# A change to a kernel

A Trainium2 kernel in Tile. Each change is traced through the code before it is run; then its result is given, and at the end why.

## The inputs

From the reference program:

~~~python
D_MODEL = 1024
BATCH = 1
SEQ = 1024
DEPTH = 1
CHUNK = 64
N_META = 16
D_MIX = D_MODEL
D_LRU = D_MIX // 2
D_ATT = D_MIX - D_LRU
N_ATT_HEADS = 4
ATT_VDIM = D_ATT // N_ATT_HEADS
ATT_QKDIM = ATT_VDIM // 2
D_QK = N_ATT_HEADS * 2 * ATT_QKDIM
ROT_DIM = ATT_QKDIM // 4
ROPE_THETA = 500000.0
N_LRU_BLOCKS = 8
LRU_BLOCK = D_LRU // N_LRU_BLOCKS
CONV_W = 4
LRU_C = 8.0
Q_BLOCK = 128
EPS = 1e-6
SUBLN_EPS = 1e-5
D_IN = 2 * D_QK + D_ATT + D_ATT + D_LRU + D_LRU
kernel_name = "hybrid_diffattn_rglru_meta_chunk_causal"
_first_inputs = setup_inputs
_narrow_inputs = setup_inputs
~~~

The reference program's inputs, by name, type and shape:

~~~text
x: float32 [1, 1024, 1024]
meta_tokens: float32 [16, 1024]
norm_w: float32 [1, 1024]
w_in: float32 [1, 1024, 3072]
conv_w: float32 [1, 4, 512]
conv_b: float32 [1, 512]
w_rgate: float32 [1, 8, 64, 64]
b_rgate: float32 [1, 512]
w_igate: float32 [1, 8, 64, 64]
b_igate: float32 [1, 512]
lru_L: float32 [1, 512]
lambda_q1: float32 [1, 64]
lambda_k1: float32 [1, 64]
lambda_q2: float32 [1, 64]
lambda_k2: float32 [1, 64]
subln_w: float32 [1, 128]
w_out: float32 [1, 1024, 1024]
final_norm_w: float32 [1024]
~~~

## The kernel

This version passes the check below.

~~~python
from contextlib import ExitStack
import numpy as np
import concourse.bass as bass
import concourse.tile as tile
from concourse import mybir
from concourse._compat import with_exitstack
F32 = mybir.dt.float32
F32R = mybir.dt.float32r
F16 = mybir.dt.float16
BF16 = mybir.dt.bfloat16
AF = mybir.ActivationFunctionType
OP = mybir.AluOpType
AX = mybir.AxisListType
P = 128
NM = 16
S = 1024
T = NM + S
D = 1024
KC = D // P
NT = S // P
NH = 4
NMAP = 8
NB = 4
LAM_INIT = 0.2
EPS = 1e-6
SUBLN_EPS = 1e-5
LOG2E = 1.4426950408889634
NEG = -3.0e38
G_XL, G_GL, G_Q, G_K, G_GA, G_V = range(6)
@with_exitstack
def hybrid_layer_kernel(ctx: ExitStack, tc: tile.TileContext, xT, x, metaT, meta, w6, nwT,
                        par, wg, lamv, subw, w_out, fnw, cosT, sinT, ident, sel, bmask, out):
    nc = tc.nc
    V, A, G, PE = nc.vector, nc.scalar, nc.gpsimd, nc.tensor
    dma = nc.sync.dma_start
    const = ctx.enter_context(tc.tile_pool(name="const", bufs=1))
    big = ctx.enter_context(tc.tile_pool(name="big", bufs=1))
    dram = ctx.enter_context(tc.tile_pool(name="dram", bufs=1, space=bass.MemoryType.DRAM))
    psS = ctx.enter_context(tc.tile_pool(name="psS", bufs=2, space=bass.MemoryType.PSUM))
    psM = ctx.enter_context(tc.tile_pool(name="psM", bufs=3, space=bass.MemoryType.PSUM))
    psO = ctx.enter_context(tc.tile_pool(name="psO", bufs=1, space=bass.MemoryType.PSUM))
    ctx.enter_context(tc.manual_schedule())
    BUFS = {"X": 16, "W": 10, "raw": 5, "work": 12, "K": 4, "V": 4}
    def slot(tag, shape, dt=F32, name=None):
        return big.tile(shape, dt, tag=tag, bufs=BUFS[tag], name=name or tag)
    def cst(shape, dt=F32, name=None):
        return const.tile(shape, dt, name=name)
    def bank(shape, dt=F32, name="psm"):
        return psM.tile(shape, dt, tag="M", name=name)
    def two_banks():
        return psS.tile([P, S], F32, tag="S", name="pss")
    bg = []
    credit = [0.0]
    def tick(us):
        credit[0] = min(credit[0] + us, 4.0)
        while bg and bg[0][0] <= credit[0]:
            c, f = bg.pop(0)
            credit[0] -= c
            if f is None:
                break
            f()
    def later(*items):
        bg.extend(items)
    def soon(*items):
        bg[0:0] = items
    CH = 1.3
    nw = cst([P, KC], name="nw")
    dma(nw, nwT)
    xs, wt = {}, {}
    f2 = {g: cst([P, KC], name=f"f2_{g}") for g in (G_Q, G_K, G_V)}
    ss = cst([P, NT + 1], name="ss")
    V.memset(ss, 1.0)
    def xk(hl, h, k):
        return xs[hl, h, k // 2][:, k % 2, :]
    def load_x(k, h):
        c = slice(h * 512, (h + 1) * 512)
        if k % 2 == 0:
            for hl in range(2):
                xs[hl, h, k // 2] = slot("X", [P, 2, 512], F32R, name="xs")
        r = slot("work", [P, 512], name="xraw")
        dma(r, xT[k * P:(k + 1) * P, c])
        hi, lo = xk(0, h, k), xk(1, h, k)
        A.activation(hi, r, AF.Copy, scale=nw[:, k:k + 1])
        V.scalar_tensor_tensor(lo, r, nw[:, k:k + 1], hi.bitcast(F32), op0=OP.mult, op1=OP.subtract)
    raws = {}
    def fetch_w(g, k):
        r = raws[g, k] = slot("raw", [P, 512], name="wraw")
        dma(r, w6[g, k * P:(k + 1) * P, :])
    def split_w(g, k):
        r = raws.pop((g, k))
        w = slot("W", [P, 2, 512], F32R, name="w")
        A.activation(w[:, 0, :], r, AF.Copy)
        if g in f2:
            A.activation(w[:, 1, :], r, AF.Square, scale=nw[:, k:k + 1], accum_out=f2[g][:, k:k + 1])
        V.tensor_tensor(w[:, 1, :], r, w[:, 0, :].bitcast(F32), op=OP.subtract)
        wt[g, k] = w
    def load_xt(t):
        n = P if t < NT else NM
        r = slot("work", [n, D], name="xt")
        dma(r, x[t * P:(t + 1) * P, :] if t < NT else meta)
        A.activation(r, r, AF.Square, accum_out=ss[:n, t:t + 1])
    def fm_step(ps, g, b, k, h):
        w = wt[g, k]
        c = slice(b * P, (b + 1) * P)
        PE.matmul(ps, w[:, 0, c], xk(0, h, k), start=(k == 0), stop=False)
        PE.matmul(ps, w[:, 0, c], xk(1, h, k), start=False, stop=False)
        PE.matmul(ps, w[:, 1, c], xk(0, h, k), start=False, stop=(k == KC - 1))
    def fm_block(g, b):
        ps = two_banks()
        for k in range(KC):
            for h in range(2):
                fm_step(ps[:, h * 512:(h + 1) * 512], g, b, k, h)
            yield ps
    def tm_step(ps, g, t, k):
        h, c = t // 4, slice(t % 4 * P, (t % 4 + 1) * P)
        w = wt[g, k]
        PE.matmul(ps, xk(0, h, k)[:, c], w[:, 0, :], start=(k == 0), stop=False)
        PE.matmul(ps, xk(1, h, k)[:, c], w[:, 0, :], start=False, stop=False)
        PE.matmul(ps, xk(0, h, k)[:, c], w[:, 1, :], start=False, stop=(k == KC - 1))
    def meta_mm(ps, g, k):
        PE.matmul(ps, xm[:, k, :], wt[g, k][:, 0, :], start=(k == 0), stop=False)
        PE.matmul(ps, xm[:, k, :], wt[g, k][:, 1, :], start=False, stop=(k == KC - 1))
    def meta_rows(ps):
        m = slot("raw", [2 * NM, 512], name="mrows")
        A.copy(m, ps)
        return m
    def meta_cols(m):
        ps = bank([P, 4, NM], name="psmc")
        for b in range(4):
            PE.matmul(ps[:, b, :], m[:, b * P:(b + 1) * P], sl[:, 0:NM], start=True, stop=True)
        mc = cst([P, 4, NM], name="mcol")
        V.tensor_copy(mc, ps)
        return mc
    def head_start(k):
        fetch_w(G_XL, k)
        split_w(G_XL, k)
        load_x(k, 0)
        load_x(k, 1)
    pxa, pxb = two_banks(), two_banks()
    px6, px7, px8 = (bank([P, 512], name="psx") for _ in range(3))
    px9 = psO.tile([P, 512], F32, tag="O", name="psx4")
    halves = [(pxa[:, 0:512], pxa[:, 512:]), (pxb[:, 0:512], pxb[:, 512:]), (px6, px7), (px8, px9)]
    for k in range(KC - 2):
        head_start(k)
        for h in range(2):
            for b in range(NB):
                fm_step(halves[b][h], G_XL, b, k, h)
        if k == 1:
            xm_raw = slot("raw", [P, KC, NM], name="xm_raw")
            dma(xm_raw, metaT)
            pr = cst([P, NB, 8], name="pr")
            dma(pr, par)
            lm = slot("raw", [P, 4, 64], name="lm")
            dma(lm, bass.AP(tensor=lamv.tensor, offset=lamv.offset, ap=[[0, P], [64, 4], [1, 64]]))
            sl = cst([32, P], name="sl")
            dma(sl, sel)
            sw8 = cst([P, 1], name="sw8")
            dma(sw8, subw)
        if k >= 2:
            load_xt(2 * k - 4)
            load_xt(2 * k - 3)
        if k == 3:
            xm = cst([P, KC, 2 * NM], F32R, name="xm")
            xmf = slot("raw", [P, KC, NM], name="xmf")
            V.tensor_tensor(xmf, xm_raw, nw.unsqueeze(2).to_broadcast([P, KC, NM]), op=OP.mult)
            V.tensor_copy(xm[:, :, 0:NM], xmf)
            V.tensor_tensor(xm[:, :, NM:], xmf, xm[:, :, 0:NM].bitcast(F32), op=OP.subtract)
            pw = cst([P, 16], name="pw")
            V.memset(pw, -0.5)
            two = cst([P, 16], name="two")
            V.memset(two, 2.0)
            e16 = cst([P, 1], name="e16")
            V.memset(e16, 2.0 ** -116)
            mone = cst([P, 1], name="mone")
            V.memset(mone, -1.0)
            V.tensor_scalar(sw8, sw8, 1.0 - LAM_INIT, None, op0=OP.mult)
            lp = slot("raw", [P, 2, 64], name="lp")
            V.tensor_tensor(lp, lm[:, 0:2, :], lm[:, 2:4, :], op=OP.mult)
            ld = cst([P, 2], name="ld")
            V.tensor_reduce(ld, lp, axis=AX.X, op=OP.add)
            V.tensor_scalar(ld, ld, LOG2E, None, op0=OP.mult)
            G.tensor_tensor(ld, two[:, 0:2], ld, op=OP.pow)
            nL = cst([P, NB], name="nL")
            V.tensor_scalar(nL, pr[:, :, 7], -1.0, None, op0=OP.mult)
            e = cst([P, NB], name="spe")
            V.tensor_tensor(e, nL, pr[:, :, 7], op=OP.min)
            V.tensor_scalar(e, e, LOG2E, None, op0=OP.mult)
            G.tensor_tensor(e, two[:, 0:NB], e, op=OP.pow)
    load_xt(NT)
    head_start(KC - 2)
    head_start(KC - 1)
    fetch_w(G_K, 0)
    fetch_w(G_K, 1)
    split_w(G_K, 0)
    fetch_w(G_K, 2)
    split_w(G_K, 1)
    fetch_w(G_K, 3)
    rstd = cst([P, NT + 1], name="rstd")
    V.tensor_scalar(ss, ss, 1.0 / D, EPS, op0=OP.mult, op1=OP.add)
    G.tensor_tensor(rstd, ss, pw[:, :NT + 1], op=OP.pow)
    r_d = dram.tile([1, T], F32, name="r_d")
    rt = r_d.tensor
    dma(bass.AP(tensor=rt, offset=r_d.offset, ap=[[1, NM], [1, 1]]), rstd[:NM, NT:NT + 1])
    dma(bass.AP(tensor=rt, offset=r_d.offset + NM, ap=[[1, P], [P, NT]]), rstd[:, 0:NT])
    Rb = slot("V", [P, T], name="Rb")
    dma(Rb, bass.AP(tensor=rt, offset=r_d.offset, ap=[[0, P], [1, T]]))
    def last_two(b):
        for k in (KC - 2, KC - 1):
            for h in range(2):
                fm_step(halves[b][h], G_XL, b, k, h)
    XL = [slot("work", [P, T], name="XL") for _ in range(NB)]
    def xl_evac(b):
        if b < 2:
            V.tensor_tensor(XL[b][:, NM:], (pxa, pxb)[b], Rb[:, NM:], op=OP.mult)
        else:
            for h in range(2):
                s = slice(NM + h * 512, NM + (h + 1) * 512)
                V.tensor_tensor(XL[b][:, s], halves[b][h], Rb[:, s], op=OP.mult)
    last_two(2)
    xl_evac(2)
    last_two(0)
    xl_evac(0)
    last_two(1)
    psmx = bank([2 * NM, 512], name="psmr")
    for k in range(6):
        meta_mm(psmx, G_XL, k)
    xl_evac(1)
    for k in range(2, 6):
        split_w(G_K, k)
        if k < 4:
            fetch_w(G_K, k + 2)
    last_two(3)
    for k in (6, 7):
        meta_mm(psmx, G_XL, k)
    mrx = meta_rows(psmx)
    xl_evac(3)
    for k in (6, 7):
        fetch_w(G_K, k)
        split_w(G_K, k)
    nlam = cst([P, 1], name="nlam")
    V.tensor_tensor(nlam, ld[:, 1:2], ld[:, 0:1], op=OP.subtract)
    V.tensor_scalar(nlam, nlam, -LAM_INIT, None, op0=OP.add)
    lnsw = cst([P, 1], name="lnsw")
    V.tensor_scalar(lnsw, nlam, -1.0, None, op0=OP.mult)
    V.tensor_tensor(lnsw, lnsw, nlam, op=OP.max)
    V.tensor_scalar(lnsw, lnsw, float(T), 1.0, op0=OP.mult, op1=OP.add)
    A.activation(lnsw, lnsw, AF.Ln)
    V.tensor_scalar(lnsw, lnsw, -1.0, 14.0 / LOG2E, op0=OP.mult, op1=OP.add)
    z = cst([P, NB], name="spz")
    V.tensor_scalar(z, e, 2.0, None, op0=OP.add)
    V.reciprocal(z, z)
    V.tensor_tensor(z, z, e, op=OP.mult)
    z2 = cst([P, NB], name="spz2")
    V.tensor_tensor(z2, z, z, op=OP.mult)
    sp4 = cst([P, NB], name="sp4")
    V.tensor_scalar(sp4, z2, 1.0 / 17, 1.0 / 15, op0=OP.mult, op1=OP.add)
    for c in (13, 11, 9, 7, 5, 3, 1):
        V.tensor_tensor(sp4, sp4, z2, op=OP.mult)
        V.tensor_scalar(sp4, sp4, 1.0 / c, None, op0=OP.add)
    V.scalar_tensor_tensor(sp4, sp4, 2.0, z, op0=OP.mult, op1=OP.mult)
    V.scalar_tensor_tensor(sp4, nL, 0.0, sp4, op0=OP.max, op1=OP.add)
    V.tensor_scalar(sp4, sp4, 4.0, None, op0=OP.mult)
    wgr = slot("V", [P, NB, 2, P], name="wgr")
    dma(wgr, wg)
    cosR = slot("K", [P, T], name="cosR")
    dma(cosR, cosT)
    sinR = slot("K", [P, T], name="sinR")
    dma(sinR, sinT)
    idf = cst([P, P], name="idf")
    dma(idf, ident)
    idh = cst([P, P], F16, name="idh")
    ones = cst([P, P], name="ones")
    V.memset(ones, 1.0)
    mask = cst([P, T], BF16, name="mask")
    def xl_meta():
        mc = meta_cols(mrx)
        for b in range(NB):
            V.tensor_tensor(XL[b][:, 0:NM], mc[:, b, :], Rb[:, 0:NM], op=OP.mult)
    sc = cst([P, 3], name="sc")
    isc = cst([P, 3], name="isc")
    def f16_scale(g):
        j = {G_Q: 0, G_K: 1, G_V: 2}[g]
        ps = bank([P, KC], name="psf")
        PE.matmul(ps, ones, f2[g], start=True, stop=True)
        f = cst([P, 1], name=f"f{g}")
        V.tensor_reduce(f, ps, axis=AX.X, op=OP.add)
        V.tensor_scalar(f, f, 2.0 ** -80, 2.0 ** -20, op0=OP.max, op1=OP.mult)
        G.tensor_tensor(sc[:, j:j + 1], f, pw[:, 0:1], op=OP.pow)
        V.reciprocal(isc[:, j:j + 1], sc[:, j:j + 1])
    lru_d = dram.tile([P, NB, 2, S], F32R, name="lru_d")
    L = [{} for _ in range(NB)]
    def lru_conv(b):
        xx = XL[b]
        def init():
            c = L[b]["c"] = slot("work", [P, T], name="xc")
            A.activation(c, xx, AF.Identity, scale=pr[:, b, 3:4], bias=pr[:, b, 4:5])
        def tap(j):
            c, o = L[b]["c"], 3 - j
            V.scalar_tensor_tensor(c[:, o:], xx[:, :T - o], pr[:, b, j:j + 1], c[:, o:],
                                   op0=OP.mult, op1=OP.add)
        later((0, init), (1.2, lambda: tap(2)), (1.2, lambda: tap(1)), (1.2, lambda: tap(0)))
    def lru_split(b):
        def hi():
            L[b]["ch"] = slot("K", [P, S], F32R, name="xch")
            L[b]["cl"] = slot("K", [P, S], F32R, name="xcl")
            A.copy(L[b]["ch"], L[b]["c"][:, NM:])
        def lo():
            V.tensor_tensor(L[b]["cl"], L[b]["c"][:, NM:], L[b]["ch"].bitcast(F32), op=OP.subtract)
        later((0, hi), (1.15, lo))
    def lru_gates(b):
        def gate(j, h):
            ch, cl = L[b]["ch"], L[b]["cl"]
            if h == 0:
                L[b]["ti"[j]] = slot("work", [P, T], name=f"gate{j}")
            r, bias = L[b]["ti"[j]], pr[:, b, 5 + j:6 + j]
            if h == 2:
                ps = bank([P, NM], name="psgm")
                PE.matmul(ps, wgr[:, b, j, :], L[b]["c"][:, 0:NM], start=True, stop=True)
                A.activation(r[:, 0:NM], ps, AF.Sigmoid, bias=bias)
                return
            ps = bank([P, 512], name="psg")
            s = slice(h * 512, (h + 1) * 512)
            PE.matmul(ps, wgh[:, b, j, :], ch[:, s], start=True, stop=False)
            PE.matmul(ps, wgh[:, b, j, :], cl[:, s], start=False, stop=False)
            PE.matmul(ps, wgl[:, b, j, :], ch[:, s], start=False, stop=True)
            A.activation(r[:, NM + h * 512:NM + (h + 1) * 512], ps, AF.Sigmoid, bias=bias)
        def tanh():
            t = L[b]["t"]
            A.activation(t, t, AF.Tanh, scale=sp4[:, b:b + 1])
            a = L[b]["a"] = slot("work", [P, T], name="a")
            A.activation(a, t, AF.Identity, bias=1.0)
        for j in range(2):
            for h in range(3):
                later((0, lambda j=j, h=h: gate(j, h)), (0, None))
        later((0, tanh))
    def lru_decay(b):
        def rec(q):
            s = slice(q * 208, (q + 1) * 208)
            V.reciprocal(L[b]["a"][:, s], L[b]["a"][:, s])
        def ic():
            V.tensor_tensor(L[b]["i"], L[b]["i"], L[b]["c"], op=OP.mult)
        later(*[(1.35, lambda q=q: rec(q)) for q in range(5)], (1.15, ic))
    def lru_scan(b):
        def root():
            A.activation(L[b]["t"], L[b]["t"], AF.Sqrt, scale=2.0 ** 116, bias=e16)
        def mult():
            t = L[b]["t"]
            V.scalar_tensor_tensor(t, t, 2.0 ** -57, L[b]["a"], op0=OP.mult, op1=OP.mult)
            A.activation(L[b]["a"], L[b]["a"], AF.Identity, scale=2.0, bias=mone)
        def drive():
            t, i = L[b]["t"], L[b]["i"]
            V.tensor_tensor(t[:, 1:], t[:, 1:], i[:, 1:], op=OP.mult)
            V.tensor_copy(t[:, 0:1], i[:, 0:1])
        def scan():
            V.tensor_tensor_scan(L[b]["i"], L[b]["a"], L[b]["t"], 0.0, op0=OP.mult, op1=OP.add)
        return [(0, root), (1.2, mult), (1.2, drive), (1.15, scan)]
    def gl_evac(b, ps):
        def scale():
            g = L[b]["g"] = slot("work", [P, S], name="gl")
            V.tensor_tensor(g, ps, Rb[:, NM:], op=OP.mult)
            sg = L[b]["s"] = slot("work", [P, S], name="gls")
            A.activation(sg, g, AF.Sigmoid)
        def silu():
            V.tensor_tensor(L[b]["g"], L[b]["g"], L[b]["s"], op=OP.mult)
        return [(1.13, scale)], [(1.13, silu)]
    def lru_out(b):
        def mul():
            g = L[b]["g"]
            V.tensor_tensor(g, g, L[b]["i"][:, NM:], op=OP.mult)
            yh = L[b]["yh"] = slot("work", [P, S], F32R, name="yh")
            A.copy(yh, g)
            nc.gpsimd.dma_start(lru_d[:, b, 0, :], yh)
        def lo():
            yl = slot("work", [P, S], F32R, name="yl")
            V.tensor_tensor(yl, L[b]["g"], L[b]["yh"].bitcast(F32), op=OP.subtract)
            nc.gpsimd.dma_start(lru_d[:, b, 1, :], yl)
        later((1.13, mul), (1.13, lo))
    qk_d = {G_Q: dram.tile([NMAP, P, S], F16, name="q_d"), G_K: dram.tile([NMAP, P, T], F16, name="k_d")}
    def qk_evac(g, b, ps):
        n0 = NM if g == G_Q else 0
        n = T - n0
        j = 0 if g == G_Q else 1
        d = qk_d[g]
        B = {}
        def rope0():
            B["f"], B["tmp"] = slot("work", [P, n], name="qk"), slot("work", [P, n], name="ropet")
            V.tensor_tensor(B["f"][:, NM - n0:], ps, cosR[:, NM:], op=OP.mult)
        def rope1(a):
            o, i = slice(a, a + 64), slice(64 - a, 128 - a)
            V.tensor_tensor(B["tmp"][o, NM - n0:], ps[i], sinR[i, NM:], op=OP.mult)
        def rope2():
            f, tmp = B["f"], B["tmp"]
            if g == G_K:
                m = kst["mc"]
                V.tensor_tensor(f[:, 0:NM], m[:, 0, :], cosR[:, 0:NM], op=OP.mult)
                for a in (0, 64):
                    o, i = slice(a, a + 64), slice(64 - a, 128 - a)
                    V.tensor_tensor(tmp[o, 0:NM], m[i, 0, :], sinR[i, 0:NM], op=OP.mult)
            V.tensor_tensor(f, f, tmp, op=OP.add)
        def scale():
            f = B["f"] = slot("work", [P, n], name="qk")
            V.tensor_tensor(f[:, NM - n0:], ps, Rb[:, NM:], op=OP.mult)
            if g == G_K:
                V.tensor_tensor(f[:, 0:NM], kst["mc"][:, b, :], Rb[:, 0:NM], op=OP.mult)
        def store(hl, o):
            if b == 0:
                for half in range(2):
                    nc.gpsimd.dma_start(d[:, hl * 64 + half * 8:hl * 64 + half * 8 + 8, :],
                                        o[half * 64:(half + 1) * 64, :])
            else:
                r0 = hl * 64 + 16 * b
                nc.gpsimd.dma_start(d[:, r0:r0 + 16, :], o)
        def hi():
            h = B["h"] = slot("work", [P, n], F16, name="f16h")
            A.activation(h, B["f"], AF.Copy, scale=sc[:, j:j + 1])
            store(0, h)
        def lo():
            o = slot("work", [P, n], F16, name="f16l")
            V.scalar_tensor_tensor(o, B["f"], sc[:, j:j + 1], B["h"], op0=OP.mult, op1=OP.subtract)
            store(1, o)
        if b == 0:
            first = [(1.15, rope0), (1.15, lambda: rope1(0)), (1.15, lambda: rope1(64))]
            if g == G_K:
                first.append((0.2, k_meta))
            first.append((1.15, rope2))
        else:
            first = [(1.15, scale)]
        return first + [(0, hi), (1.2, lo)]
    kst = {}
    def k_meta():
        ps = bank([P, 4, NM], name="psmc")
        m = kst["rows"]
        for b in range(4):
            PE.matmul(ps[:, b, :], m[:, b * P:(b + 1) * P], sl[:, 0:NM], start=True, stop=True)
        kst["mc"] = cst([P, 4, NM], name="mcol")
        V.tensor_copy(kst["mc"], ps)
    def tables():
        V.tensor_tensor(cosR, cosR, Rb, op=OP.mult)
        V.tensor_tensor(sinR, sinR, Rb, op=OP.mult)
    def gate_weights():
        nonlocal wgh, wgl
        wgh = slot("V", [P, NB, 2, P], F32R, name="wgh")
        wgl = slot("V", [P, NB, 2, P], F32R, name="wgl")
        A.copy(wgh, wgr)
        V.tensor_tensor(wgl, wgr, wgh.bitcast(F32), op=OP.subtract)
        V.tensor_copy(idh, idf)
    def masks():
        V.memset(mask, 0.0)
        V.memset(mask[0:64, T - 64:], NEG)
    def run_group(g, nxt, evac):
        plan = {}
        for k in range(KC):
            at = 16 + 5 + 2 * k if k < 2 else 24 + k - 2
            plan.setdefault(at, []).append((0.6, lambda k=k: split_w(nxt, k)))
            plan.setdefault(at - 3, []).append((0, lambda k=k: fetch_w(nxt, k)))
        n = 0
        for b in range(4):
            for ps in fm_block(g, b):
                soon(*plan.get(n, []))
                n += 1
                tick(CH)
            evac(b, ps)
    wgh = wgl = None
    later((0.6, xl_meta), (2.3, tables), (1.15, gate_weights))
    lru_conv(0)
    lru_split(0)
    lru_conv(1)
    lru_gates(0)
    later((0.6, masks))
    lru_split(1)
    lru_conv(2)
    lru_decay(0)
    lru_gates(1)
    lru_split(2)
    lru_conv(3)
    lru_decay(1)
    later(*lru_scan(0))
    later(*lru_scan(1))
    def k_evac(b, ps):
        if b == 0:
            f16_scale(G_K)
            psm = bank([2 * NM, 512], name="psmr")
            for k in range(KC):
                meta_mm(psm, G_K, k)
            kst["rows"] = meta_rows(psm)
        soon(*qk_evac(G_K, b, ps))
    run_group(G_K, G_GL, k_evac)
    def g_evac(b, ps):
        first, second = gl_evac(b, ps)
        soon(*first)
        bg[min(len(bg), 3):min(len(bg), 3)] = second
        if b == 0:
            lru_out(0)
            lru_gates(2)
            lru_split(3)
        if b == 1:
            lru_out(1)
            lru_decay(2)
            lru_gates(3)
            later(*lru_scan(2))
        if b == 2:
            lru_out(2)
            lru_decay(3)
            later(*lru_scan(3))
        if b == 3:
            lru_out(3)
    run_group(G_GL, G_Q, g_evac)
    def q_evac(b, ps):
        if b == 0:
            f16_scale(G_Q)
        soon(*qk_evac(G_Q, b, ps))
    run_group(G_Q, G_V, q_evac)
    K = []
    def load_k():
        for m in range(0, NMAP, 2):
            kt = slot("K", [P, 2, T], F16, name="kst")
            dma(kt, qk_d[G_K][m:m + 2].rearrange("m p t -> p m t"))
            K.extend([kt[:, 0, :], kt[:, 1, :]])
    esc = cst([P, 1], name="esc")
    nesc = cst([P, 1], name="nesc")
    rsv = cst([P, NT + 1], name="rsv")
    vt = {}
    def v_tile(t):
        ps = bank([P, 512], name="psv")
        for k in range(KC):
            tm_step(ps, G_V, t, k)
            if k % 2 and k < KC - 1:
                yield
        if t // 2 not in vt:
            vt[t // 2] = slot("V", [P, 2, 2, 512], F16, name="v")
        d = vt[t // 2]
        A.activation(d[:, t % 2, 0, :], ps, AF.Copy, scale=rsv[:, t:t + 1])
        V.scalar_tensor_tensor(d[:, t % 2, 1, :], ps, rsv[:, t:t + 1], d[:, t % 2, 0, :],
                               op0=OP.mult, op1=OP.subtract)
        yield
    ga_d = dram.tile([NT, P, 512], F32, name="ga_d")
    def ga_tile(t):
        ps = bank([P, 512], name="psga")
        for k in range(KC):
            tm_step(ps, G_GA, t, k)
            if k % 2 and k < KC - 1:
                yield
        g = slot("raw", [P, 512], name="ga")
        A.activation(g, ps, AF.Copy, scale=rstd[:, t:t + 1])
        nc.gpsimd.dma_start(ga_d[t], g)
        yield
    gates = {}
    def silu_gates(t):
        g = slot("W", [P, 2, NH, P], name="gate")
        sg = slot("W", [P, 2, NH, P], name="gsig")
        dma(g, ga_d[t - 1:t + 1].rearrange("t p (h d) -> p t h d", h=NH))
        A.activation(sg, g, AF.Sigmoid)
        V.tensor_tensor(g, g, sg, op=OP.mult)
        gates[t], gates[t - 1] = g[:, 1], g[:, 0]
    vm = cst([P, 2, 512], F16, name="vm")
    def v_meta():
        ps = bank([2 * NM, 512], name="psmr")
        for k in range(KC):
            meta_mm(ps, G_V, k)
            if k % 4 == 3:
                yield
        m = meta_rows(ps)
        bm = slot("raw", [P, 512], name="bm")
        dma(bm, bmask)
        yield
        ps1 = bank([P, 1], name="psvr")
        PE.matmul(ps1, sl[0:NM, :], rsv[0:NM, NT:NT + 1], start=True, stop=True)
        rr = cst([P, 1], name="rr")
        V.tensor_copy(rr, ps1)
        ps = bank([P, 512], name="psvm")
        PE.matmul(ps, sl, m, start=True, stop=True)
        V.scalar_tensor_tensor(bm, ps, rr, bm, op0=OP.mult, op1=OP.mult)
        V.tensor_copy(vm[:, 0, :], bm)
        V.tensor_tensor(vm[:, 1, :], bm, vm[:, 0, :], op=OP.subtract)
        yield
    QT = {}
    def load_q(i):
        q = slot("work", [P, 2, NMAP, P], F16, name="qt")
        c = slice(i * P, (i + 1) * P)
        d = qk_d[G_Q]
        dma(q[:, 0], d[:, :, c].rearrange("m p t -> p m t"))
        dma(q[0:64, 1], d[:, 64:128, c].rearrange("m p t -> p m t"))
        dma(q[64:128, 1], d[:, 0:64, c].rearrange("m p t -> p m t"))
        QT[i] = q
    st = {}
    order = [(i, h) for i in range(NT - 1, -1, -1) for h in range(NH)]
    def begin(i):
        n = NM + P * (i + 1)
        d = st[i] = dict(n=n, k0=NM if n > 1024 else 0,
                         sm=cst([P, 2, NH], name=f"sums{i}"), mx=cst([P, 2, NH], name=f"mx{i}"),
                         rec=cst([P, 2, NH], name=f"rec{i}"),
                         wm=const.tile([P, 2, NH, NM], F16, tag="wm", bufs=3, name="wm"),
                         e={}, w={}, wT={})
        if d["k0"]:
            pm = bank([P, NMAP, NM], name="pssm")
            q = QT[i]
            for m in range(NMAP):
                PE.matmul(pm[:, m, :], q[:, 0, m, :], K[m][:, 0:NM], start=True, stop=False)
                PE.matmul(pm[:, m, :], q[:, 1, m, :], K[m][:, 0:NM], start=False, stop=True)
            sme = cst([P, NMAP, NM], name="sme")
            V.tensor_copy(sme, pm)
            m2 = cst([P, NMAP], name="m2")
            V.tensor_reduce(m2, sme, axis=AX.X, op=OP.max)
            d["sme"], d["m2"] = sme, m2
    def scores(i, h, a):
        d = st[i]
        n, k0, q, m = d["n"], d["k0"], QT[i], 2 * h + a
        ps = two_banks()
        for s0 in range(0, n - k0, 512):
            s1 = min(s0 + 512, n - k0)
            PE.matmul(ps[:, s0:s1], q[:, 0, m, :], K[m][:, k0 + s0:k0 + s1], start=True, stop=False)
            PE.matmul(ps[:, s0:s1], q[:, 1, m, :], K[m][:, k0 + s0:k0 + s1], start=False, stop=True)
        e = slot("work", [P, T], name="e")
        mx = d["mx"][:, a, h:h + 1]
        V.tensor_tensor_reduce(out=e[:, k0:n], in0=ps[:, 0:n - k0], in1=mask[:, T - n + k0:],
                               op0=OP.add, op1=OP.max, scale=1.0, scalar=NEG, accum_out=mx)
        if k0:
            V.tensor_copy(e[:, 0:NM], d["sme"][:, m, :])
            V.tensor_tensor(mx, mx, d["m2"][:, m:m + 1], op=OP.max)
        V.tensor_scalar(mx, mx, nesc, lnsw, op0=OP.mult, op1=OP.add)
        A.activation(e[:, 0:n], e[:, 0:n], AF.Exp, scale=esc, bias=mx, accum_out=d["sm"][:, a, h:h + 1])
        d["e"][h, a] = e
    def combine(i, h):
        d = st[i]
        n = d["n"]
        e0, e1 = d["e"][h, 0], d["e"][h, 1]
        V.reciprocal(d["rec"][:, :, h], d["sm"][:, :, h])
        rat = d["mx"][:, 1, h:h + 1]
        V.scalar_tensor_tensor(rat, d["rec"][:, 1, h:h + 1], nlam, d["sm"][:, 0, h:h + 1],
                               op0=OP.mult, op1=OP.mult)
        V.scalar_tensor_tensor(e0[:, 0:n], e1[:, 0:n], rat, e0[:, 0:n], op0=OP.mult, op1=OP.add)
    def halve(i, h):
        d = st[i]
        n, e0 = d["n"], d["e"][h, 0]
        w = slot("work", [P, 2, T], F16, name="w16")
        V.tensor_copy(w[:, 0, 0:n], e0[:, 0:n])
        V.tensor_tensor(w[:, 1, 0:n], e0[:, 0:n], w[:, 0, 0:n], op=OP.subtract)
        G.tensor_copy(d["wm"][:, :, h, :], w[:, :, 0:NM])
        d["w"][h] = w
    def transposes(i, h, hl):
        d = st[i]
        w, nb = d["w"][h], i + 1
        if hl == 0:
            d["wT"][h] = slot("work", [P, 2, NT, P], F16, name="wT")
        pt = bank([P, 1024], F16, name="pt")
        for b in range(nb):
            PE.transpose(pt[:, b * P:(b + 1) * P], w[:, hl, NM + b * P:NM + (b + 1) * P], idh)
        A.copy(d["wT"][h][:, hl].rearrange("p b q -> p (b q)")[:, 0:nb * P], pt[:, 0:nb * P])
    def weighted(i, h):
        d = st[i]
        nb = i + 1
        if h == 0:
            d["O"] = psO.tile([P, 512], F32, tag="O", name="O")
        O, wT = d["O"], d["wT"][h]
        c = slice(h * P, (h + 1) * P)
        for b in range(nb):
            v = vt[b // 2]
            PE.matmul(O[:, c], wT[:, 0, b, :], v[:, b % 2, 0, c], start=(b == 0 and h == 0), stop=False)
            PE.matmul(O[:, c], wT[:, 0, b, :], v[:, b % 2, 1, c], start=False, stop=False)
            PE.matmul(O[:, c], wT[:, 1, b, :], v[:, b % 2, 0, c], start=False, stop=False)
    def meta_t(i):
        d = st[i]
        pt = bank([P, P], F16, name="ptm")
        PE.transpose(pt, d["wm"].rearrange("p a h k -> p (a h k)"), idh)
        d["mT"] = const.tile([P, P], F16, tag="mT", bufs=2, name="mT")
        A.copy(d["mT"], pt)
    def meta_weighted(i):
        d = st[i]
        O, mT = d["O"], d["mT"]
        PE.matmul(O, mT, vm[:, 0, :], start=False, stop=False)
        PE.matmul(O, mT, vm[:, 1, :], start=False, stop=True)
    def finish(i):
        d = st[i]
        O = d["O"]
        r0 = d["rec"][:, 0, :]
        V.tensor_scalar(r0, r0, isc[:, 2:3], None, op0=OP.mult)
        o = slot("raw", [P, NH, P], name="o")
        A.copy(o.rearrange("p h d -> p (h d)"), O)
        so = d["sm"][:, 0, :]
        sq = const.tile([P, P], F32, tag="sq", bufs=1, name="sq")
        for h in range(NH):
            A.activation(sq, o[:, h, :], AF.Square, scale=r0[:, h:h + 1], accum_out=so[:, h:h + 1])
        V.tensor_scalar(so, so, 1.0 / P, SUBLN_EPS, op0=OP.mult, op1=OP.add)
        G.tensor_tensor(so, so, pw[:, 0:NH], op=OP.pow)
        d["o"] = o
    def gate_o(i):
        d = st[i]
        o, r0, g = d["o"], d["rec"][:, 0, :], gates[i]
        V.tensor_tensor(r0, r0, d["sm"][:, 0, :], op=OP.mult)
        for h in range(NH):
            V.scalar_tensor_tensor(o[:, h, :], o[:, h, :], r0[:, h:h + 1], g[:, h, :],
                                   op0=OP.mult, op1=OP.mult)
    def o_t(i):
        d = st[i]
        pa = bank([P, NH, P], name="pa")
        for h in range(NH):
            PE.transpose(pa[:, h, :], d["o"][:, h, :], idf)
        at = slot("W", [P, 2, NH, P], F32R, name="at")
        A.copy(at[:, 0], pa)
        V.tensor_tensor(at[:, 1], pa, at[:, 0].bitcast(F32), op=OP.subtract)
        d["at"] = at
    wo = {}
    def load_wo(k):
        r = slot("W", [P, D], name="woraw")
        dma(r, w_out[k * P:(k + 1) * P, :])
        h = slot("X", [P, D], F32R, name="woh")
        l = slot("X", [P, D], F32R, name="wol")
        wo[k] = (h, l)
        if k < NH:
            A.activation(h, r, AF.Copy, scale=sw8)
            V.scalar_tensor_tensor(l, r, sw8, h.bitcast(F32), op0=OP.mult, op1=OP.subtract)
        else:
            A.copy(h, r)
            V.tensor_tensor(l, r, h.bitcast(F32), op=OP.subtract)
    fn = []
    s2 = cst([P, NT, 2], name="s2")
    V.memset(s2, 0.0)
    def proj_loads(i):
        d = st[i]
        d["lr"] = slot("W", [P, NB, 2, P], F32R, name="lr")
        nc.gpsimd.dma_start(d["lr"], lru_d[:, :, :, i * P:(i + 1) * P])
        d["xr"] = slot("W", [P, D], name="xres")
        dma(d["xr"], x[i * P:(i + 1) * P, :])
    def out_proj(i):
        d = st[i]
        at, lr, xr = d["at"], d["lr"], d["xr"]
        for hf in range(2):
            s = slice(hf * 512, (hf + 1) * 512)
            ps = bank([P, 512], name="pso")
            for n, k in enumerate(list(range(NH, KC)) + list(range(NH))):
                if k < NH:
                    lh, ll = at[:, 0, k, :], at[:, 1, k, :]
                else:
                    lh, ll = lr[:, k - NH, 0, :], lr[:, k - NH, 1, :]
                wh, wl = wo[k]
                PE.matmul(ps, lh, wh[:, s], start=(n == 0), stop=False)
                PE.matmul(ps, ll, wh[:, s], start=False, stop=False)
                PE.matmul(ps, lh, wl[:, s], start=False, stop=(n == KC - 1))
                if n % 2 and n < KC - 1:
                    yield
            V.tensor_tensor(xr[:, s], xr[:, s], ps, op=OP.add)
            A.activation(ps, xr[:, s], AF.Square, accum_out=s2[:, i, hf:hf + 1])
            if hf == 0:
                yield
        t = s2[:, i, 0:1]
        V.tensor_tensor(t, t, s2[:, i, 1:2], op=OP.add)
        V.tensor_scalar(t, t, 1.0 / D, EPS, op0=OP.mult, op1=OP.add)
        G.tensor_tensor(t, t, pw[:, 0:1], op=OP.pow)
        for hf in range(2):
            s = slice(hf * 512, (hf + 1) * 512)
            V.scalar_tensor_tensor(xr[:, s], xr[:, s], t, fn[hf], op0=OP.mult, op1=OP.mult)
            dma(out[i * P:(i + 1) * P, s], xr[:, s])
        yield
    fill = []
    def run_fill(n):
        while n > 0 and fill:
            try:
                next(fill[0])
                tick(CH)
                n -= 1
            except StopIteration:
                fill.pop(0)
    def scales():
        f16_scale(G_V)
        V.tensor_tensor(esc, isc[:, 0:1], isc[:, 1:2], op=OP.mult)
        V.tensor_scalar(esc, esc, 0.125, None, op0=OP.mult)
        V.tensor_scalar(nesc, esc, -1.0, None, op0=OP.mult)
        V.tensor_scalar(rsv, rstd, sc[:, 2:3], None, op0=OP.mult)
    def ga_split(k):
        split_w(G_GA, k)
        if k < 6:
            fetch_w(G_GA, k + 2)
    def last_v(t):
        fetch_w(G_GA, 0)
        fetch_w(G_GA, 1)
        n = 0
        for _ in v_tile(t):
            yield
            for k in (2 * n, 2 * n + 1):
                soon((0.6, lambda k=k: ga_split(k)))
            n += 1
    for t in range(NT - 1):
        fill.append(v_tile(t))
    fill.append(v_meta())
    fill.append(last_v(NT - 1))
    for t in range(NT - 1, -1, -1):
        fill.append(ga_tile(t))
    run_fill(2)
    load_k()
    scales()
    run_fill(3)
    load_q(NT - 1)
    run_fill(5)
    NS = len(order)
    PF = [9, 8, 9] + [5] * 5 + [4] * 3 + [3] * 40
    PROJ = 11
    ready, gated = [], []
    for s in range(NS + 8):
        n = PF[s]
        f1, f2_, f3 = (n + 2) // 3, (n + 1) // 3, n // 3
        cur = order[s] if s < NS else None
        com = order[s - 1] if 0 <= s - 1 < NS else None
        tra = order[s - 2] if 0 <= s - 2 < NS else None
        wei = order[s - 3] if 0 <= s - 3 < NS else None
        if s == PROJ:
            for k in (0, 1, 2, 3):
                load_wo(k)
            for hf in range(2):
                fn.append(slot("raw", [P, 512], name="fn"))
                dma(fn[hf], bass.AP(tensor=fnw.tensor, offset=fnw.offset + hf * 512, ap=[[0, P], [1, 512]]))
        if cur:
            i, h = cur
            if h == 0:
                begin(i)
            scores(i, h, 0)
            if h == 1 and i > 0:
                load_q(i - 1)
        run_fill(f1)
        if tra:
            transposes(*tra, 0)
        if com:
            combine(*com)
        if cur:
            scores(i, h, 1)
        run_fill(f2_)
        if tra:
            transposes(*tra, 1)
        if com:
            halve(*com)
        run_fill(f3)
        if gated:
            j = gated.pop(0)
            o_t(j)
            fill.append(out_proj(j))
        if ready and (s >= PROJ or gates.get(ready[0])):
            j = ready.pop(0)
            proj_loads(j)
            gate_o(j)
            gated.append(j)
        if wei:
            weighted(*wei)
            if wei[1] == NH - 1:
                meta_weighted(wei[0])
                finish(wei[0])
                ready.append(wei[0])
            elif wei[1] == NH - 2:
                meta_t(wei[0])
        if s == PROJ - 3:
            silu_gates(7)
            for k in (4, 5, 6, 7):
                later((1.2, lambda k=k: load_wo(k)))
        if s == PROJ:
            silu_gates(5)
        if s == PROJ + 8:
            silu_gates(3)
            silu_gates(1)
    run_fill(1000)
_INS = ["xT", "x", "metaT", "meta", "w6", "nwT", "par", "wg", "lamv", "subw", "w_out", "fnw",
        "cosT", "sinT", "ident", "sel", "bmask"]
def _layout(i):
    f = np.float32
    a = {k: np.asarray(v) for k, v in i.items()}
    x = a["x"][0]
    meta = a["meta_tokens"]
    w = a["w_in"][0]
    perm = [m * 64 + half * 8 + j for half in range(2) for m in range(NMAP) for j in range(8)]
    perm += [m * 64 + 16 * b + j for b in range(1, 4) for m in range(NMAP) for j in range(16)]
    perm = np.array(perm)
    cols = [w[:, 2048:2560], w[:, 2560:3072], w[:, 0:512][:, perm], w[:, 512:1024][:, perm],
            w[:, 1536:2048], w[:, 1024:1536]]
    par = np.concatenate([a["conv_w"][0], a["conv_b"], a["b_rgate"], a["b_igate"], a["lru_L"]], 0)
    par = par.reshape(8, NB, P).transpose(2, 1, 0)
    wg = np.zeros((P, NB, 2, P), f)
    for n in range(8):
        b, o = n // 2, (n % 2) * 64
        wg[o:o + 64, b, 0, o:o + 64] = a["w_rgate"][0, n]
        wg[o:o + 64, b, 1, o:o + 64] = a["w_igate"][0, n]
    inv = np.power(np.float64(500000.0), -np.arange(0, 16, 2) / 16).astype(f)
    ang = (np.arange(T, dtype=f)[:, None] * inv[None, :]).astype(np.float64)
    row = np.arange(P) % 8
    cosT = np.cos(ang).astype(f).T[row]
    sinT = np.sin(ang).astype(f).T[row]
    sinT = np.concatenate([sinT[:64], -sinT[64:]], 0)
    r = np.arange(P)
    sel = (np.arange(32)[:, None] % NM == r[None, :] % NM).astype(f)
    bmask = ((r[:, None] % 64) // NM == np.arange(512)[None, :] // P).astype(f)
    return dict(
        xT=x.T, x=x, metaT=meta.T.reshape(KC, P, NM).transpose(1, 0, 2), meta=meta,
        w6=np.stack(cols), nwT=a["norm_w"][0].reshape(KC, P).T, par=par, wg=wg,
        lamv=np.concatenate([a["lambda_q1"], a["lambda_q2"], a["lambda_k1"], a["lambda_k2"]], 0),
        subw=a["subln_w"][0].reshape(P, 1), w_out=a["w_out"][0], fnw=a["final_norm_w"],
        cosT=cosT, sinT=sinT, ident=np.eye(P, dtype=f), sel=sel, bmask=bmask)
def kernel(**inputs):
    import concourse.bacc as bacc
    from concourse.bass_utils import run_bass_kernel_spmd
    arrs = _layout(inputs)
    nc = bacc.Bacc("TRN2", target_bir_lowering=False, num_devices=1)
    arrays, args = {}, []
    for name in _INS:
        a = np.ascontiguousarray(arrs[name])
        arrays[f"in_{name}_dram"] = a
        args.append(nc.dram_tensor(f"in_{name}_dram", a.shape, mybir.dt.from_np(a.dtype),
                                   kind="ExternalInput").ap())
    args.append(nc.dram_tensor("out_0_dram", (S, D), F32, kind="ExternalOutput").ap())
    with tile.TileContext(nc) as tc:
        hybrid_layer_kernel(tc, *args)
    r = run_bass_kernel_spmd(nc, [arrays], core_ids=[0])
    return r.results[0]["out_0_dram"].reshape(1, S, D)
~~~

## The check

Each version is built for the chip and then run in the instruction-level simulator with its race detector on. The run must end, and the outputs must be finite and agree with the reference within bounds. A version can fail by a data race, a semaphore race, a deadlock, NaN or inf, wrong values, a read of memory that it has not written, or a refusal by the build. The simulator fills memory that was never written with NaN and refuses most reads of bytes that still belong to an earlier tile. Tile gives a tile its slot at its first write; tiles of one tag take their slots in the order in which the code first writes them, while other ready work may be reordered; a deadlock over slots is found when the kernel is built.

## Change 1, to the kernel above

~~~diff
--- before.py
+++ after.py
@@ -51,7 +51,13 @@
         return psS.tile([P, S], F32, tag="S", name="pss")
     bg = []
     credit = [0.0]
+    chains = []
+    def chain(g):
+        chains.append(g)
     def tick(us):
+        for g in list(chains):
+            if next(g, "end") == "end":
+                chains.remove(g)
         credit[0] = min(credit[0] + us, 4.0)
         while bg and bg[0][0] <= credit[0]:
             c, f = bg.pop(0)
@@ -421,7 +427,7 @@
         if b == 0:
             first = [(1.15, rope0), (1.15, lambda: rope1(0)), (1.15, lambda: rope1(64))]
             if g == G_K:
-                first.append((0.2, k_meta))
+                first += [(0, None), (0.2, k_meta)]
             first.append((1.15, rope2))
         else:
             first = [(1.15, scale)]
@@ -452,7 +458,7 @@
         for k in range(KC):
             at = 16 + 5 + 2 * k if k < 2 else 24 + k - 2
             plan.setdefault(at, []).append((0.6, lambda k=k: split_w(nxt, k)))
-            plan.setdefault(at - 3, []).append((0, lambda k=k: fetch_w(nxt, k)))
+            plan.setdefault(at - 5, []).append((0, lambda k=k: fetch_w(nxt, k)))
         n = 0
         for b in range(4):
             for ps in fm_block(g, b):
@@ -545,13 +551,23 @@
         nc.gpsimd.dma_start(ga_d[t], g)
         yield
     gates = {}
-    def silu_gates(t):
-        g = slot("W", [P, 2, NH, P], name="gate")
-        sg = slot("W", [P, 2, NH, P], name="gsig")
-        dma(g, ga_d[t - 1:t + 1].rearrange("t p (h d) -> p t h d", h=NH))
-        A.activation(sg, g, AF.Sigmoid)
-        V.tensor_tensor(g, g, sg, op=OP.mult)
-        gates[t], gates[t - 1] = g[:, 1], g[:, 0]
+    def silu_gates(ts):
+        gs = []
+        for t in ts:
+            g = slot("W", [P, 2, NH, P], name="gate")
+            dma(g, ga_d[t - 1:t + 1].rearrange("t p (h d) -> p t h d", h=NH))
+            gs.append(g)
+        for _ in range(4):
+            yield
+        sgs = []
+        for g in gs:
+            sg = slot("W", [P, 2, NH, P], name="gsig")
+            A.activation(sg, g, AF.Sigmoid)
+            sgs.append(sg)
+        yield
+        for t, g, sg in zip(ts, gs, sgs):
+            V.tensor_tensor(g, g, sg, op=OP.mult)
+            gates[t], gates[t - 1] = g[:, 1], g[:, 0]
     vm = cst([P, 2, 512], F16, name="vm")
     def v_meta():
         ps = bank([2 * NM, 512], name="psmr")
@@ -562,6 +578,8 @@
         m = meta_rows(ps)
         bm = slot("raw", [P, 512], name="bm")
         dma(bm, bmask)
+        yield
+        yield
         yield
         ps1 = bank([P, 1], name="psvr")
         PE.matmul(ps1, sl[0:NM, :], rsv[0:NM, NT:NT + 1], start=True, stop=True)
@@ -676,42 +694,54 @@
         V.tensor_scalar(r0, r0, isc[:, 2:3], None, op0=OP.mult)
         o = slot("raw", [P, NH, P], name="o")
         A.copy(o.rearrange("p h d -> p (h d)"), O)
+        yield
         so = d["sm"][:, 0, :]
         sq = const.tile([P, P], F32, tag="sq", bufs=1, name="sq")
         for h in range(NH):
             A.activation(sq, o[:, h, :], AF.Square, scale=r0[:, h:h + 1], accum_out=so[:, h:h + 1])
+        yield
+        yield
         V.tensor_scalar(so, so, 1.0 / P, SUBLN_EPS, op0=OP.mult, op1=OP.add)
         G.tensor_tensor(so, so, pw[:, 0:NH], op=OP.pow)
-        d["o"] = o
-    def gate_o(i):
-        d = st[i]
-        o, r0, g = d["o"], d["rec"][:, 0, :], gates[i]
-        V.tensor_tensor(r0, r0, d["sm"][:, 0, :], op=OP.mult)
+        yield
+        while i not in gates:
+            yield
+        g = gates[i]
+        V.tensor_tensor(r0, r0, so, op=OP.mult)
         for h in range(NH):
             V.scalar_tensor_tensor(o[:, h, :], o[:, h, :], r0[:, h:h + 1], g[:, h, :],
                                    op0=OP.mult, op1=OP.mult)
-    def o_t(i):
-        d = st[i]
+        while len(wo) < KC:
+            yield
+        proj_loads(i)
+        yield
         pa = bank([P, NH, P], name="pa")
         for h in range(NH):
-            PE.transpose(pa[:, h, :], d["o"][:, h, :], idf)
+            PE.transpose(pa[:, h, :], o[:, h, :], idf)
         at = slot("W", [P, 2, NH, P], F32R, name="at")
         A.copy(at[:, 0], pa)
         V.tensor_tensor(at[:, 1], pa, at[:, 0].bitcast(F32), op=OP.subtract)
         d["at"] = at
+        yield
+        fill.append(out_proj(i))
     wo = {}
-    def load_wo(k):
-        r = slot("W", [P, D], name="woraw")
-        dma(r, w_out[k * P:(k + 1) * P, :])
-        h = slot("X", [P, D], F32R, name="woh")
-        l = slot("X", [P, D], F32R, name="wol")
-        wo[k] = (h, l)
-        if k < NH:
-            A.activation(h, r, AF.Copy, scale=sw8)
-            V.scalar_tensor_tensor(l, r, sw8, h.bitcast(F32), op0=OP.mult, op1=OP.subtract)
-        else:
-            A.copy(h, r)
-            V.tensor_tensor(l, r, h.bitcast(F32), op=OP.subtract)
+    def load_wo(ks):
+        for k in ks:
+            r = slot("W", [P, D], name="woraw")
+            dma(r, w_out[k * P:(k + 1) * P, :])
+            yield
+            yield
+            h = slot("X", [P, D], F32R, name="woh")
+            l = slot("X", [P, D], F32R, name="wol")
+            wo[k] = (h, l)
+            if k < NH:
+                A.activation(h, r, AF.Copy, scale=sw8)
+                yield
+                V.scalar_tensor_tensor(l, r, sw8, h.bitcast(F32), op0=OP.mult, op1=OP.subtract)
+            else:
+                A.copy(h, r)
+                yield
+                V.tensor_tensor(l, r, h.bitcast(F32), op=OP.subtract)
     fn = []
     s2 = cst([P, NT, 2], name="s2")
     V.memset(s2, 0.0)
@@ -742,15 +772,19 @@
             A.activation(ps, xr[:, s], AF.Square, accum_out=s2[:, i, hf:hf + 1])
             if hf == 0:
                 yield
-        t = s2[:, i, 0:1]
+        chain(final_norm(i))
+        yield
+    def final_norm(i):
+        xr, t = st[i]["xr"], s2[:, i, 0:1]
         V.tensor_tensor(t, t, s2[:, i, 1:2], op=OP.add)
         V.tensor_scalar(t, t, 1.0 / D, EPS, op0=OP.mult, op1=OP.add)
         G.tensor_tensor(t, t, pw[:, 0:1], op=OP.pow)
+        yield
         for hf in range(2):
             s = slice(hf * 512, (hf + 1) * 512)
             V.scalar_tensor_tensor(xr[:, s], xr[:, s], t, fn[hf], op0=OP.mult, op1=OP.mult)
-            dma(out[i * P:(i + 1) * P, s], xr[:, s])
-        yield
+        yield
+        dma(out[i * P:(i + 1) * P, :], xr)
     fill = []
     def run_fill(n):
         while n > 0 and fill:
@@ -787,33 +821,38 @@
         fill.append(ga_tile(t))
     run_fill(2)
     load_k()
+    run_fill(1)
     scales()
-    run_fill(3)
     load_q(NT - 1)
-    run_fill(5)
+    run_fill(9)
     NS = len(order)
-    PF = [9, 8, 9] + [5] * 5 + [4] * 3 + [3] * 40
+    PF = [8, 8, 9] + [5] * 5 + [4] * 3 + [3] * 40
     PROJ = 11
-    ready, gated = [], []
-    for s in range(NS + 8):
+    for s in range(NS + 4):
         n = PF[s]
         f1, f2_, f3 = (n + 2) // 3, (n + 1) // 3, n // 3
         cur = order[s] if s < NS else None
         com = order[s - 1] if 0 <= s - 1 < NS else None
         tra = order[s - 2] if 0 <= s - 2 < NS else None
         wei = order[s - 3] if 0 <= s - 3 < NS else None
+        if s == PROJ - 3:
+            chain(load_wo((4, 5, 6, 7)))
+        if s == PROJ - 1:
+            chain(silu_gates((7, 5)))
         if s == PROJ:
-            for k in (0, 1, 2, 3):
-                load_wo(k)
+            chain(load_wo((0, 2)))
+            chain(load_wo((1, 3)))
             for hf in range(2):
                 fn.append(slot("raw", [P, 512], name="fn"))
                 dma(fn[hf], bass.AP(tensor=fnw.tensor, offset=fnw.offset + hf * 512, ap=[[0, P], [1, 512]]))
+        if s == PROJ + 8:
+            chain(silu_gates((3, 1)))
         if cur:
             i, h = cur
             if h == 0:
                 begin(i)
             scores(i, h, 0)
-            if h == 1 and i > 0:
+            if h == 0 and i > 0:
                 load_q(i - 1)
         run_fill(f1)
         if tra:
@@ -828,33 +867,18 @@
         if com:
             halve(*com)
         run_fill(f3)
-        if gated:
-            j = gated.pop(0)
-            o_t(j)
-            fill.append(out_proj(j))
-        if ready and (s >= PROJ or gates.get(ready[0])):
-            j = ready.pop(0)
-            proj_loads(j)
-            gate_o(j)
-            gated.append(j)
+        tick(0)
         if wei:
             weighted(*wei)
             if wei[1] == NH - 1:
                 meta_weighted(wei[0])
-                finish(wei[0])
-                ready.append(wei[0])
+                chain(finish(wei[0]))
             elif wei[1] == NH - 2:
                 meta_t(wei[0])
-        if s == PROJ - 3:
-            silu_gates(7)
-            for k in (4, 5, 6, 7):
-                later((1.2, lambda k=k: load_wo(k)))
-        if s == PROJ:
-            silu_gates(5)
-        if s == PROJ + 8:
-            silu_gates(3)
-            silu_gates(1)
-    run_fill(1000)
+    while fill or chains:
+        run_fill(1)
+        if not fill:
+            tick(0)
 _INS = ["xT", "x", "metaT", "meta", "w6", "nwT", "par", "wg", "lamv", "subw", "w_out", "fnw",
         "cosT", "sinT", "ident", "sel", "bmask"]
 def _layout(i):
~~~

### Trace

1. The diff, in order.
 - `tick` now advances every generator in `chains` once per call, then serves `bg`.
 - `k_meta` moves one tick later (tag `raw` rows, `mcol`).
 - Weight fetches in `run_group` go from `at - 3` to `at - 5` (tag `raw`, 5 slots).
 - `silu_gates` becomes a generator over two pairs (tag `W`, 10 slots).
 - `v_meta` gains two yields (`raw`, `psM`).
 - `finish`, `gate_o`, `proj_loads` and `o_t` merge into one chain (`raw`, `psO`, `W`, `psM`).
 - `load_wo` becomes a generator (`W`, `X`).
 - `final_norm` is split from `out_proj`; one output DMA replaces two.
 - `scales` and `load_q(NT - 1)` move; later `load_q` calls go from `h == 1` to `h == 0` (tag `work`, 12).
 - The driver gets `tick(0)`, new chain starts, and a tail loop.

2. `raw` in `run_group`. Fetches now fall at n = 16, 18, 19..24 and splits at 21, 23, 24..29. Live tiles are 4 at n=20; at n=21 split 0 precedes fetch 4, so 4; at n=22, 5; at n=23 split 1 precedes fetch 6, so 5; at n=24 split 2 precedes fetch 7, so 5. Each tick adds 1.3 credit and the front split costs 0.6, so none is left behind. Is `kst["rows"]` a sixth? The first evac is after tick 8. rope0 and the two rope1 run in ticks 9, 10 and 11, the `None` breaks, and `k_meta` runs in tick 12. The rows are gone by n=16. `rope2` follows `k_meta` in the list. Closed.

3. `scales` before `rsv` is read? `run_fill(2)` and `run_fill(1)` give three steps of `v_tile(0)`, which yields after k=1, 3 and 5. The read `scale=rsv[:, t:t + 1]` is in step four. Closed.

4. Is `q_d` fully stored before `load_q(NT - 1)`, now after three ticks instead of five? The last evac puts (1.15, scale), (0, hi), (1.2, lo) at the front of `bg`. Tick 1 runs scale and hi, and tick 2 at 1.45 or more runs lo. All stores precede the load in code order. Closed.

5. `work` with `load_q` at h=0. Two `qt`, up to three `e`, one `w` and two `wT` make 8 at the peak of a step, under 12. At s=0 only two `qt` and two `e` are live. Closed by the count.

6. `O` has one slot. `chain(finish(...))` at the end of step s is advanced at the latest by `tick(0)` in step s+1, which precedes that step's `weighted`. `A.copy(..., O)` therefore precedes the next `O`. Closed.

7. How many ticks does each step give? Fill steps total 7·4 + 6 + 4 + 8·4 = 70. Twelve are spent before s=0; then 8+8+9 makes 37 after s=2, 62 after s=7, 66 after s=8, 70 after s=9. From s=10 `fill` is empty, and `run_fill` calls `tick` only after a successful `next`. Each step then gives just the one `tick(0)`, until some `fill.append(out_proj(i))`.

8. `load_wo((4, 5, 6, 7))` starts at s=8: 5 ticks in s=8, 5 in s=9, one each after that. The k=7 copy is at s=11 and its subtraction at s=12. `X`: the h=1 `xs` tiles are released after `ga_tile(4)` (step 54, s=6), giving 8 slots for four pairs; the h=0 ones are released by step 70. `W` beside eight GA weights holds one `woraw`, so 9. Closed.

9. `load_wo((0, 2))` and `load_wo((1, 3))` start at s=11 with one tick per step: DMA at 11, copies of 0 and 1 at 13, subtraction and next DMA at 14, copies of 2 and 3 at 16, end at 17. So `len(wo) == KC` holds after s=16. `silu_gates((7, 5))` loads at s=10, allocates `gsig` at s=14 and sets gates 7..4 at s=15.

10. The finish chains.
 - finish(7) waits for gates, gates its `o` at s=16, then sees `wo` full at s=17: `proj_loads(7)`. At s=18 it writes `at`; at s=19 it appends `out_proj(7)`.
 - finish(6), chained at the end of s=10, gates at s=15, does `proj_loads(6)` at s=17, `at` at s=18, appends at s=19.
 - finish(5), chained at the end of s=14, takes steps at 15, 16, 17 and 18; at its fifth, s=19, gates and `wo` are there, so it runs `proj_loads(5)`.
 - finish(4), chained at the end of s=18, takes its first step at s=19.
 `raw` at s=15 holds fn, fn, o7, o6, o5 = 5; o7 and o6 leave at s=18 before o4. `raw` fits.

11. `W` at the `tick(0)` of s=19. Suspicion: does `silu_gates((3, 1))`, chained at the start of s=19 and last in `chains`, find two free slots? Live tiles with accesses still ahead in the code:
 - the gate pair (5,4), read by finish(4) later: 1;
 - `lr`, `xr`, `at` of 7, whose `out_proj` first runs at s=20: 3;
 - `lr`, `xr`, `at` of 6: 3;
 - `lr`, `xr` of 5, just written earlier in this tick: 2.
 That is 9. The first step of `silu_gates` writes both gate tiles in a row, making 10 and then 11. `BUFS["W"]` is 10. The eleventh write has no slot in code order.

12. Can later work release one? The earliest releases are `lr` of 7 at `out_proj(7)` step 6 (s=21), and pair (5,4) at finish(4)'s fifth step. Before them, at s=20, finish(5) runs `A.copy(at[:, 0], pa)`. `at` is the next `W` tile, so it must come after the blocked gate tile. The Trainium skill states that the ScalarE queue is strict FIFO, so in traced order ScalarE stops there, and VectorE at the following subtraction.

13. Does TensorE still reach `out_proj(7)` step 6? After step 1, `psM` holds `ps`, `pa` (unread) and the first `pt`, whose evacuation is `A.copy` on the stopped ScalarE. `transposes(*tra, 1)` needs a fourth bank tile, and `psM` has 3. TensorE halts after step 2 of `out_proj(7)`, before `lr` is finished with. finish(4)'s squares also sit behind the same ScalarE copy. The cycle closes: gate slot, then `lr` release, then TensorE, then ScalarE, then the `at` slot, then the gate slot.

14. Could reordering rescue it? Only if `out_proj(7)` and its evacuations are moved ahead of the blocked copies on three engines. The kernel enters `tc.manual_schedule()`, which suggests the written order is kept, though its exact freedom is not printed. The old order started `out_proj(7)` soon after s=11.

15. Remaining places. `final_norm` writes both halves before its one DMA, and `xr` stays live through it. The `l` of the last `load_wo` is written at s=17, before `out_proj` at s=20. `v_meta`'s `m` and `bm` finish before `last_v` fetches. No fault there.

16. Weighing: values, addresses and write-before-read hold. The one fault is the `W` tag, oversubscribed 11 to 10 at s=19 because `out_proj` is held back by one-tick steps. The forecast is a slot deadlock found at build; the doubt is how far ready work may be moved past the blocked write.

Verdict before the run: it deadlocks (chance of passing: 21 in 100).

### Result

The version deadlocked.

~~~text
DeadlockException: Deadlock detected!
Tile gate_3628 (needed by I-3629, InstDMACopy from kernel.py::558) is waiting for a slot of tag 'W' of pool 'big' (bufs=10); all of that tag's slots are held by at_3546, at_3554, gate_2973, gate_3626, lr_3474, lr_3478, lr_3619, xres_3476, xres_3480, xres_3621.
Tile pt_3701 (needed by I-3702, InstMatmult from kernel.py::665) is waiting for a slot of tag 'M' of pool 'psM' (bufs=3); all of that tag's slots are held by pa_3665, pso_3658, pt_3679.
If the tiles on a line above must be live at the same time, raise bufs= for their tag or give some of them another tag.
  line 929, in kernel: with tile.TileContext(nc) as tc:
~~~

## Trying a fix

Steps 11 to 13 found this fault. gate_3628 is the second tile of `silu_gates((3, 1))`. The ten `W` holders are pair (5,4), gate_3626, three `lr`, three `xres` and two `at`. The psM line, with pt_3701 refused, is the stopped TensorE of step 13. A repair has to bound the projections in flight.

~~~diff
--- before.py
+++ after.py
@@ -712,6 +712,7 @@
             V.scalar_tensor_tensor(o[:, h, :], o[:, h, :], r0[:, h:h + 1], g[:, h, :],
                                    op0=OP.mult, op1=OP.mult)
-        while len(wo) < KC:
+        while len(wo) < KC or len(held) == 2:
             yield
+        held.append(i)
         proj_loads(i)
         yield
@@ -725,4 +726,5 @@
         yield
         fill.append(out_proj(i))
+    held = []
     wo = {}
     def load_wo(ks):
@@ -786,4 +788,5 @@
         yield
         dma(out[i * P:(i + 1) * P, :], xr)
+        held.pop()
     fill = []
     def run_fill(n):
~~~

Two projections hold at most six `W` tiles. At s=20 finish(4) frees pair (5,4) just before both `gsig` tiles arrive: 6+2+2 is exactly 10. Delaying only the gates would leave `proj_loads(4)` over the limit. Waiting chains keep `o` longer: at s=23 `raw` holds two `fn` and three `o`, exactly 5. `final_norm` always runs, so the wait ends. The zero margins and any fault hidden behind this one remain the risk. Chance of passing: 85 in 100.

The patched version passed the check.

The patched version passed in the simulator; it was not run on a chip. The patch cures the fault: `held` caps the open projections at two, and all chains remain. By the code's count `proj_loads(5)` moves from s=19, before `out_proj(7)`, to s=23, after it. The pass agrees with the counts of exactly 10 `W` tiles and 5 `raw` tiles but leaves no slack shown for either.

## Why change 1 failed

Tiles of one tag are first written in code order, so at every such write the tiles with accesses still ahead must leave a slot free, unless other ready work that can run before the write releases one. The change sets no limit on open projection sets: `while len(wo) < KC: yield` lets tiles 7 and 6 through at s=17 and tile 5 at s=19, before `out_proj(7)` has begun.

The earlier passing kernel kept the sets few by popping one `ready` tile per step and starting `out_proj` promptly. The build stops while ordering instructions, so no program exists.

The trace in hindsight. The forecast of the trace was right. Step 11 decided it, and step 13 named the bank half exactly. Recounting the 70 fill steps, the one-tick steps and the finish chains of steps 7 to 10 changes nothing.

One slip: step 14 says the old order "started `out_proj(7)` soon after s=11"; it was appended at the end of s=10 and first runs in s=11 itself.

Step 14 also left open, under `manual_schedule()`, whether reordering could rescue the blocked write. The result settles that it did not here. The patched version passed with the early gate fetch left where it was, so bounding the open projections was enough.

To carry over. When straight-line work becomes generators advanced once per tick, count the tiles of each tag in code order at every first write, above all where several chains meet in one tick, and include the steps where the fill list is empty and the consumer has not yet started.
